# A change to a kernel

A Trainium2 kernel in raw Bass. Each change is traced through the code before it is run; then its result is given, and at the end why.

## The inputs

From the reference program:

~~~python
D_MODEL = 1024
BATCH = 1
SEQ = 256
DEPTH = 1
SSM_HEADS = 16
SSM_HEAD_DIM = 64
SSM_WIDTH = SSM_HEADS * SSM_HEAD_DIM
SSM_GROUPS = 2
SSM_STATE = 128
CONV_WIDTH = 4
CHUNK = 128
CONV_DIM = SSM_WIDTH + 2 * SSM_GROUPS * SSM_STATE
ATT_HEADS = 16
ATT_HEAD_DIM = 64
ATT_WIDTH = ATT_HEADS * ATT_HEAD_DIM
Q_BLOCK = 128
MIX_WIDTH = SSM_WIDTH + ATT_WIDTH
D_FF = 4 * D_MODEL
SPLITS = [SSM_WIDTH,
          SSM_WIDTH + CONV_DIM,
          SSM_WIDTH + CONV_DIM + SSM_HEADS,
          SSM_WIDTH + CONV_DIM + SSM_HEADS + ATT_WIDTH,
          SSM_WIDTH + CONV_DIM + SSM_HEADS + 2 * ATT_WIDTH,
          SSM_WIDTH + CONV_DIM + SSM_HEADS + 3 * ATT_WIDTH]
IN_COLS = SPLITS[-1] + ATT_HEADS
DEEPNORM_ALPHA = (2.0 * DEPTH) ** 0.25
DEEPNORM_BETA = (8.0 * DEPTH) ** -0.25
LN_EPS = 1e-5
RMS_EPS = 1e-5
DEPTH_2 = 2
N_MIXERS = 4
N_MEM = 256
EPS = 1e-6
NEG = -1e30
D_FF_2 = ((8 * D_MODEL // 3 + 255) // 256) * 256
POOL_WINDOWS = (2, 4, 8, 16)
NSA_HEADS = 16
def setup_inputs(seed=0):
    out = dict(first_inputs(seed))
    for name, value in second_inputs(seed + 1).items():
        if name != "x":
            out[name + "_2"] = value
    return out
def setup_inputs(seed=0):
    import zlib
    import numpy as np
    out = dict(_drawn_inputs(seed))
    spreads = {}
    factors = {'b_ada': 3.237,
     'conv_b': 8.0,
     'ssm_norm_w': 3.103,
     'attn_norm_w': 3.121,
     'ln1_b': 5.349,
     'ln2_b': 5.633,
     'ffn1_norm_2': 5.324,
     'mix_norm_2': 3.997,
     'xattn_norm_2': 8.0,
     'mem_norm_2': 8.0,
     'ffn2_norm_2': 6.377,
     'pool_b_2': 3.204,
     'nsa_cmp_pos_2': 2.68,
     'final_norm_2': 2.804}
    for name, (base, spread) in spreads.items():
        noise = np.random.default_rng([zlib.crc32(name.encode()), seed]).standard_normal(out[name].shape)
        drawn = base * np.exp(spread * noise) if base else spread * noise
        out[name] = __import__('jax').numpy.asarray(drawn.astype(out[name].dtype))
    for name, factor in factors.items():
        out[name] = (out[name] * factor).astype(out[name].dtype)
    return out
~~~

## The kernel

This version passes the check below. Parts that the changes do not touch are left out, as marked.

~~~python
from contextlib import ExitStack
import concourse.bass as bass
from concourse import mybir
F32 = mybir.dt.float32
F32R = mybir.dt.float32r
ACT = mybir.ActivationFunctionType
ALU = mybir.AluOpType
AX = mybir.AxisListType
P = 128
S = 256
D = 1024
KC = D // P
H = 16
HD = 64
XH = 4
G_KV = 4
NCMP = (S - 32) // 16 + 1
GB = G_KV * NCMP
HB = 8 * NCMP
CMP_J = 16
HID1 = 4 * D // P
HID2 = 22
RING = 4
SLOT = 2048
AHEAD = 2
# ... lines 26 to 36 left out
_FFN = lambda l, f: [(f"f{f}in{l}", HID2, SLOT), (f"f{f}out{l}", 16, 11 * P)]
_XMEM = lambda l: [(f"xk{l}", 4, SLOT), (f"xv{l}", 4, SLOT)]
_PIECES = {"xk1a": ("xk1", 0), "xk1b": ("xk1", 1), "xk1c": ("xk1", 2)}
_XATTN = lambda l: [(f"xq{l}", 4, SLOT), (f"xo{l}", 4, SLOT)]
STAGES = (_XMEM(0) + [("dtf", 1, 256), ("xbc", 6, SLOT), ("z", 4, SLOT), ("q", 4, SLOT),
                      ("k", 4, SLOT), ("v", 4, SLOT), ("wouta", 4, SLOT), ("woutb", 4, SLOT),
# ... lines 43 to 50 stand in the diff
    "att": ([("fox", 32), ("xa0", 8), ("nsw", 64), ("xa1", 8)],
            {k: None for k in ("qk", "l", "p", "tp", "pt", "pv")} | {"o": 4}),
    "res": ([("wout", 1), ("ln1", 1), ("ffout", 1), ("ln2", 1), ("f1out0", 1), ("pool", 1), ("xo0", 1),
             ("f2out0", 1), ("f1out1", 1), ("no", 1), ("xo1", 1), ("f2out1", 1)],
            {"hi": 8, "lo": 8, "sq": 8, "acc": 8, "mean": 1, "root": 1}),
# ... lines 56 to 81 left out
        self.name, self.slots, self.size, self.n0, self.j0 = name, slots, size, n0, j0
# ... lines 83 to 91 left out
def build(nc, w, xT_d, memT_d, par_d, rows_d, cond_d, out_d):
    st = plan()
    split_order = [(s, k) for s in st.values() for k in range(s.slots)]
# ... lines 95 to 97 left out
    with ctx:
# ... lines 99 to 104 left out
        w_lo = [sb(f"w_lo{b}", [P, SLOT], F32R) for b in range(RING)]
        w_hi = [sb(f"w_hi{b}", [P, SLOT], F32R) for b in range(RING)]
        X = sb("X", [P, KC, S])
        x_hi = sb("x_hi", [P, KC, S], F32R)
        x_lo = sb("x_lo", [P, KC, S], F32R)
        memN = sb("memN", [P, KC, S])
        par = sb("par", [P, NPAR])
        rows = sb("rows", [P, 64])
        ident = sb("ident", [P, P])
# ... lines 114 to 118 left out
        zero = sb("zero", [P, 1])
        early = sb("early", [P, 1])
# ... lines 121 to 127 left out
        RT = sb("RT", [P, 2])
# ... lines 129 to 139 left out
        KD = sb("KD", [P, G_KV, 2, NCMP])
# ... lines 141 to 170 left out
        HG = place("HG", [P, 2, 60], F32, 10)
# ... lines 172 to 177 left out
        AO = place("AO", [P, 2, D], F32, 72)
# ... lines 179 to 194 left out
        qT = place("qT", [P, KC, S], F32, 16)
# ... lines 196 to 199 left out
        kw = place("kw", [P, 2, G_KV, S], F32, 32)
# ... lines 201 to 204 left out
        bk = place("bk", [P, CMP_J, G_KV, NCMP], F32, 56)
# ... lines 206 to 210 left out
        HX = place("HX", [P, 2, HB], F32, 54)
        VB = place("VB", [P, 512], F32, 56)
        GH = [place(f"GH{b}", [GB, 256], F32, 58 + b) for b in range(2)]
# ... lines 214 to 222 left out
        G = [pb(f"G{b}") for b in range(2)]
        L = [pb(f"L{b}") for b in range(2)]
        T = [pb(f"T{b}") for b in range(2)]
        O = [pb(f"O{b}") for b in range(2)]
# ... lines 227 to 230 left out
        def q(name):
            key = SHARED[name][0] if name in SHARED else name.replace(".", "_")
            if key not in sems:
                sems[key] = sem(key)
            return sems[key]
# ... lines 236 to 240 left out
        s_mm = sem("s_mm")
        s_ev = [sem(f"s_ev{b}") for b in range(2)]
# ... lines 243 to 251 left out
            if k >= MOD_LATE:
                k -= MOD_LATE
                return mod_w3[k % 2], (6 + k % 2, 16 * (k // 2 + 1))
            k -= MOD_FIRST
            return mod_w2[k % 2], (4 + k % 2, 16 * (k // 2 + 1))
# ... lines 257 to 262 stand in the diff
        def turn_of(attention_name, step):
            starts = turn_starts(attention_name)
            for turn in range(len(starts) - 1):
                if starts[turn] <= step < starts[turn + 1]:
                    return turn, step - starts[turn], starts[turn + 1] - starts[turn]
            return None, 0, 0
        def quarters(attention_name, step, first):
            turn, part, steps = turn_of(attention_name, step)
# ... lines 271 to 275 left out
        def pc(name, k=0):
            return par[:, COL[name] + k:COL[name] + k + 1]
# ... lines 278 to 286 left out
        def taken(eng, j, i=0, groups=4):
            eng.wait_ge(s_ev[j % 2], j // 2 + 1 + i * (groups // 2))
# ... lines 289 to 293 left out
        def h8(ap):
            return ap.rearrange("p (h d) -> p h d", h=8)
        block = ctx.enter_context(nc.Block())
        @block.sync
        def _(sp):
            sp.dma_start(memN[:], memT_d).then_inc(q("mem_in"), 16)
# ... lines 300 to 334 left out
        def _(pe):
            mm = nc.tensor.matmul
            def mm3(out, l_hi, l_lo, r_hi, r_lo, start, stop):
                mm(out, l_hi, r_hi, start=start, stop=False)
                mm(out, l_hi, r_lo, start=False, stop=False)
                return mm(out, l_lo, r_hi, start=False, stop=stop)
            def slot_begins(s, slot, j, i, groups):
                pe.wait_ge(s_lo, s.n0 + slot + 1 + i * RING)
# ... lines 343 to 349 stand in the diff
                wl = w_lo[n % RING][:, 0:kn * nf * P].rearrange("p (k f c) -> p k f c", k=kn, f=nf)
                by_input = [(f, k) for k in range(kn) for f in range(nf)]
                by_output = [(f, k) for f in range(nf) for k in range(kn)]
# ... lines 353 to 359 stand in the diff
                               stop and k == kn - 1 and not (ready and f < nf - 1))
                last.then_inc(s_mm, 1)
            def gemm_b(s, slot, j, x_h, x_l, width=256, ready=None, k0=0):
                n = s.n0 + slot
                slot_begins(s, slot, j, 0, 4)
                wh = w_hi[n % RING][:, 0:KC * width].rearrange("p (k c) -> p k c", k=KC)
                wl = w_lo[n % RING][:, 0:KC * width].rearrange("p (k c) -> p k c", k=KC)
                for t in range(2):
                    for k in range(KC):
                        if ready and t == 0:
                            pe.wait_ge(q(ready), nth(ready, k + 1))
                        tk = slice(t * P, t * P + P)
                        last = mm3(G[j % 2][:, t * width:(t + 1) * width], x_h[:, k0 + k, tk], x_l[:, k0 + k, tk],
                                   wh[:, k, :], wl[:, k, :], k == 0, k == KC - 1)
                last.then_inc(s_mm, 1)
            def share(attention_name, at_, x_h, x_l, ready=None):
                turn, part, steps = turn_of(attention_name, at_)
                if turn is None:
                    return
# ... lines 379 to 391 stand in the diff
                        last = mm3(G[j % 2][:, f * S:(f + 1) * S], x_h[:, k, c], x_l[:, k, c],
                                   wh[:, k, :], wl[:, k, :], k == 0, k == KC - 1)
                    else:
                        last = mm3(G[j % 2][:, f * S:(f + 1) * S], wh[:, k, c], wl[:, k, c],
                                   x_h[:, k, :], x_l[:, k, :], k == 0, k == KC - 1)
# ... lines 397 to 406 left out
            def shift(name, tiles):
                pe.wait_ge(q(name + ".xsum"), nth(name + ".xsum", tiles - 1))
                mm(L[0][:, 0:S], ones_d[:], acc[:], start=True, stop=True).then_inc(q(name + ".shift"), 1)
# ... lines 410 to 413 left out
            def filling(name, turn):
                s = st[name]
                wh = w_hi[s.n0 % RING][:, :].rearrange("p (k f c) -> p k f c", k=KC, f=2)
                wl = w_lo[s.n0 % RING][:, :].rearrange("p (k f c) -> p k f c", k=KC, f=2)
                done = [0]
                def triples(count):
                    if done[0] == 0:
                        slot_begins(s, 0, None, 0, 4)
                        if turn:
                            pe.wait_ge(q("k1_ev"), turn)
                        pe.wait_ge(q("m1.lo"), KC * (turn + 1))
# ... lines 425 to 432 left out
            def moments(name, s, nf, tiles, fill, rest_of_fill):
# ... lines 434 to 451 left out
                for ft in (KC - 2, KC - 1):
                    pe.wait_ge(q(name + ".sq8"), nth(name + ".sq8", ft + 1))
                    two = by_token(T[1], T8[:, ft, :], False, ft == KC - 1)
                two.then_inc(q(name + ".s2"), 1)
# ... lines 456 to 471 left out
            def attention(name, heads, hd, keys, qk, pv, beside=None):
                units = [(h, t) for h in range(heads) for t in range(2)]
                per = 512 // hd
                for step in range(len(units) + 3):
                    if step < len(units):
# ... lines 477 to 479 left out
                        qk(h, t, L[step % 2]).then_inc(q(name + ".qk"), 1)
# ... lines 481 to 602 left out
            for slot in range(4):
                gemm_a(s, slot, s.j0 + slot, hid_hi, hid_lo, k0=8, ready="foxt.lo" if slot == 0 else None,
                       between=(lambda: shift("wout", 4)) if slot == 2 else None)
            moments("wout", s, 2, 4, filling("xk1a", 0), 2 * KC - 6)
            def gemm_pair(s, ready, inside):
                for step in range(KC + 1):
                    for slot in range(2):
# ... lines 610 to 618 left out
                        wh = w_hi[n % RING][:, :].rearrange("p (k f c) -> p k f c", k=KC, f=2)
                        wl = w_lo[n % RING][:, :].rearrange("p (k f c) -> p k f c", k=KC, f=2)
# ... lines 621 to 639 left out
            def ffn_out(s, hidden, chunks, per_slot, shifted=None):
                kn = chunks // 2
                def tile_of(g, i=0, first=False, between=None):
                    for part in range(2):
                        if part == 1 and between:
                            between()
                        if first:
                            pe.wait_ge(q(hidden), nth(hidden, (part + 1) * kn // per_slot))
# ... lines 648 to 661 left out
            def norm_inside(slot, k):
                if (slot, k) == (0, KC - 1):
                    fill(2)
                    pe.wait_ge(q("ln2.acc"), nth("ln2.acc", KC))
                    by_token(T[0], acc, True, True).then_inc(q("ln2.mean"), 1)
# ... lines 667 to 678 left out
            def xattn(l, before):
                name = f"xa{l}"
                j = {x: st[f"x{x}{l}"].j0 for x in "qo"}
                for slot in range(4):
                    gemm_a(st[f"xq{l}"], slot, j["q"] + slot, x_hi, x_lo,
                           ready=before + ".lo" if slot == 0 else None)
# ... lines 685 to 688 left out
                def qk(h, t, bank):
# ... lines 690 to 694 left out
                transposes(name + "t", AO, lambda half: pe.wait_ge(q(name + ".o"), nth(name + ".o", 2 * half + 2)))
                for slot in range(4):
                    gemm_a(st[f"xo{l}"], slot, j["o"] + slot, hid_hi, hid_lo,
                           ready=name + "t.lo" if slot == 0 else None)
# ... lines 699 to 702 left out
            wh = w_hi[s.n0 % RING][:, :].rearrange("p (g k c) -> p g k c", g=4, k=2)
            wl = w_lo[s.n0 % RING][:, :].rearrange("p (g k c) -> p g k c", g=4, k=2)
            for g in range(4):
# ... lines 706 to 716 left out
                last.then_inc(q("pmix.mm") if g < 3 else s_mm, 1)
# ... lines 718 to 727 left out
            xattn(0, "pool")
            ffn(0, 2, "xo0")
            ffn(1, 1, "f2out0")
            for slot in range(4):
                gemm_a(st["nq"], slot, st["nq"].j0 + slot, x_hi, x_lo,
# ... lines 733 to 746 stand in the diff
                    wl = w_lo[n % RING][:, :].rearrange("p (k c) -> p k c", k=KC)
                    for k in range(KC):
# ... lines 749 to 778 stand in the diff
                for half in range(2):
# ... lines 780 to 786 stand in the diff
                        .then_inc(q("nc.pv"), 1)
            def qk_nsa(both, t, bank):
                branch, h = divmod(both, H)
                nk = P * (t + 1)
                return mm(bank[:, 0:nk], qT[:, h // 2, t * P:(t + 1) * P], (ks, kw)[branch][:, h % 2, h // 4, 0:nk],
                          start=True, stop=True)
# ... lines 793 to 799 stand in the diff
                      lambda step: share("nsw", step, x_hi, x_lo))
            gemm_b(st["xv1"], 3, st["xv1"].j0 + 3, x_hi, x_lo)
            transposes("nsat", AO, lambda half: pe.wait_ge(q("nsa.sum"), 6 + 2 * half))
            for slot in range(4):
                gemm_a(st["no"], slot, st["no"].j0 + slot, hid_hi, hid_lo,
                       ready="nsat.lo" if slot == 0 else None)
# ... lines 806 to 810 left out
            by_token(T[0], T8[:, KC - 1, :], False, True).then_inc(q("f2out1.mean"), 1)
# ... lines 812 to 816 left out
        def _(act):
            act_ = nc.scalar.activation
            own = Chain(act, "act_own")
            at = [0]
            def split(s, slot, i=0):
                n = s.n0 + slot
                act.wait_ge(s_load[n % RING], 16 * (n // RING + 1) + 16 * i)
                act_(w_hi[n % RING][:, 0:s.size], raw[n % RING][:, 0:s.size], ACT.Copy).then_inc(s_hi, 1)
            def splits_to(k):
                while at[0] <= min(k, len(split_order) - 1):
                    split(*split_order[at[0]])
                    at[0] += 1
            def result(s, slot, i=0):
                act.wait_ge(s_mm, s.n0 + slot + 1 + i * RING)
# ... lines 831 to 833 left out
            def copies(s, outs, func=ACT.Copy, scale=1.0):
                for slot in range(s.slots):
                    splits_to(s.n0 + slot + AHEAD)
                    result(s, slot)
                    act_(outs(slot), tiles2(G[(s.j0 + slot) % 2]), func, scale=scale).then_inc(s_ev[(s.j0 + slot) % 2], 1)
            def row_squares(name, src, junk):
# ... lines 840 to 843 left out
                act_(rtoks[:], rtok[:], ACT.Sqrt, bias=eps1[:], scale=1.0 / D).then_inc(q(name + ".root"), 1)
            def features_hi(name, chunk0, gain=None):
                for b in range(4):
                    act.wait_ge(q(name + ".tr"), nth(name + ".tr", b + 1))
                    for f in range(2):
                        ft = 2 * b + f
                        act_(hid_hi[:, chunk0 + ft, :], turn_bank[b][:, f * S:(f + 1) * S], ACT.Copy,
                             scale=pc(gain, ft) if gain else 1.0).then_inc(q(name + ".hi"), 1)
            def beside(attention_name, u, out):
# ... lines 853 to 859 stand in the diff
                        act.wait_ge(s_load[n % RING], 16 * (n // RING + 1))
                    last = act_(w_hi[n % RING][:, c], raw[n % RING][:, c], ACT.Copy)
                    if part == 3:
                        last.then_inc(s_hi, 1)
                        at[0] += 1
# ... lines 865 to 867 left out
            def take_mem(name, slot):
                j = st[name].j0 + slot
                result(st[name], slot)
                act_(mem_out(name, slot), tiles2(G[j % 2]), ACT.Copy).then_inc(s_ev[j % 2], 1)
# ... lines 872 to 882 left out
            def hi_and_squares(name, ft, gain, squares=True):
                if gain:
                    act_(x_hi[:, ft, :], X[:, ft, :], ACT.Copy, scale=pc(*gain(ft))).then_inc(q(name + ".hi"), 1)
# ... lines 886 to 898 left out
            def ffn_in(s, before, width, chunks):
                def slot_(slot, i=0):
                    j = s.j0 + slot
                    if chunks == 2:
                        result(s, slot, i)
                        act_(sg[slot % 2][:, :], G[j % 2][:, :], ACT.Relu).then_inc(s_ev[j % 2], 1)
# ... lines 905 to 909 left out
                    act_(hid_hi[:, bass.ds(c0, chunks), :], hb[slot % 2][:, 0:width].rearrange("p (k c) -> p k c", k=chunks),
                         ACT.Copy).then_inc(q(s.name + ".hi"), 1)
# ... lines 912 to 928 left out
            act_(T8[:], memN[:], ACT.Square).then_inc(q("mem.sq"), 1)
# ... lines 930 to 933 left out
            for ft in range(KC):
                act.wait_ge(q("mem0.t"), ft + 1)
                act_(mh[:, ft, :], T8[:, ft, :], ACT.Copy).then_inc(q("mem0.hi"), 1)
# ... lines 937 to 940 left out
            for ft in range(KC):
                act.wait_ge(q("h0.t"), ft + 1)
                act_(x_hi[:, ft, :], T8[:, ft, :], ACT.Copy).then_inc(q("h0.hi"), 1)
# ... lines 944 to 1054 left out
            def layer_norm(name, s, after, nf, per, tiles, fill, turn):
# ... lines 1056 to 1081 left out
                act_(k1[turn][:], tiles2(O[1]), ACT.Copy).then_inc(q("k1_ev"), 1)
            def after1(ft):
                if ft == 0:
                    act.wait_ge(q("ln1.mod"), 1)
                for dst in (x_hi, T8):
                    last = act_(dst[:, ft, :], X[:, ft, :], ACT.Identity, bias=ln_mod[:, 1, ft:ft + 1],
                                scale=ln_mod[:, 0, ft:ft + 1])
                last.then_inc(q("ln1.hi"), 1)
            def after2(ft):
                act_(x_hi[:, ft, :], X[:, ft, :], ACT.Identity, bias=lnf[:, 1, ft:ft + 1], scale=lnf[:, 0, ft:ft + 1])
                act_(X[:, ft, :], X[:, ft, :], ACT.Identity, bias=pc("ln2_b", ft), scale=pc("ln2_g", ft))\
                    .then_inc(q("ln2.hi"), 1)
                for done in (ft - 1,) if 0 < ft < KC - 1 else (ft - 1, ft) if ft else ():
                    act.wait_ge(q("ln2.hi"), nth("ln2.hi", done + 1))
# ... lines 1096 to 1121 left out
            for g in (0, 2):
                act.wait_ge(q("pmix.mm"), g + 1)
                for t in range(2):
                    last = act_(UT[:, t, g * S:(g + 1) * S], pool_bank[g][:, t * S:(t + 1) * S], ACT.Copy,
                                scale=RT[:, t:t + 1])
# ... lines 1127 to 1140 left out
            def both_halves(s, turn, dst, shift):
                taken(act, s.j0)
                if turn == 1:
                    act.wait_ge(q("nsa.blk"), 1)
                for half in range(2):
                    for to in range(2):
                        d_ = shift * to
                        a_, b_ = slice(half * 64, half * 64 + 64), slice(to * 64, to * 64 + 64)
                        last = act_(dst(to)[b_, half:G_KV:2, 0:S - d_], gu[turn % 2][a_, :, d_:S], ACT.Copy)
                last.then_inc(q("nsa.halves"), 1)
            def values(name, out):
# ... lines 1152 to 1154 left out
                if name == "nvs":
                    act.wait_ge(q("nsa.rt"), 1)
                for t in range(2):
                    last = act_(out[:, t, :], G[s.j0 % 2][:, t * 256:(t + 1) * 256], ACT.Copy, scale=RT[:, t:t + 1])
                last.then_inc(s_ev[s.j0 % 2], 1)
            for b, name in enumerate(("nkc", "nvc")):
                splits_to(st[name].n0 + AHEAD)
                both_halves(st[name], b, lambda to: Z, 1)
                splits_to(st[name].n0 + 1 + AHEAD)
                act.wait_ge(q("nsa.blk"), b + 1)
                if b == 0:
# ... lines 1166 to 1191 stand in the diff
            for k in range(2):
                last = act_(HX[:, k, :].rearrange("p (g h n) -> p g h n", g=G_KV, h=2),
# ... lines 1194 to 1216 stand in the diff
            take_mem("xv1", 3)
            features_hi("nsat", 0)
            residual("no", st["no"], lambda ft: ("xattn", 8 + ft), 2, 1)
            xattn(1, "no")
            ffn_in(st["f2in1"], "xo1", 256, 1)
# ... lines 1222 to 1225 left out
        def _(dve):
            v = nc.vector
            own = Chain(dve, "dve_own")
            at, mods = [0], [0]
            def modulation_half(k, f):
# ... lines 1231 to 1233 left out
                part = w_[:, f * D:(f + 1) * D]
# ... lines 1235 to 1243 left out
            def gated_update(s, g, nf, per, gate0):
# ... lines 1245 to 1250 left out
                last.then_inc(s_ev[j % 2], 1)
# ... lines 1252 to 1263 left out
            def splits_to(k):
                while at[0] <= min(k, len(split_order) - 1):
                    split(*split_order[at[0]])
                    at[0] += 1
            def result(s, slot, i=0):
                dve.wait_ge(s_mm, s.n0 + slot + 1 + i * RING)
            def splits_over(s):
                for slot in range(s.slots):
                    splits_to(s.n0 + slot + AHEAD)
# ... lines 1273 to 1281 left out
            def features_lo(name, chunk0, gain=None):
                for b in range(4):
                    dve.wait_ge(q(name + ".hi"), nth(name + ".hi", 2 * b + 2))
                    for f in range(2):
                        ft = 2 * b + f
                        v.scalar_tensor_tensor(hid_lo[:, chunk0 + ft, :], turn_bank[b][:, f * S:(f + 1) * S],
                                               pc(gain, ft) if gain else 1.0, hid_hi[:, chunk0 + ft, :].bitcast(F32),
                                               ALU.mult, ALU.subtract).then_inc(q(name + ".lo"), 1)
            def beside(attention_name, step):
# ... lines 1291 to 1297 stand in the diff
                        dve.wait_ge(s_hi, n + 1)
                    last = v.tensor_tensor(w_lo[n % RING][:, c], raw[n % RING][:, c], w_hi[n % RING][:, c].bitcast(F32),
                                           ALU.subtract)
                    if part == 3:
                        last.then_inc(s_lo, 1)
                        at[0] += 1
            def attention(name, heads, hd, keys, masks, base, take, beside_=lambda step: None):
                units = [(h, t) for h in range(heads) for t in range(2)]
                per = 512 // hd
                for step in range(len(units) + 3):
                    if step < len(units):
                        h, t = units[step]
                        nk, col = keys(t), base + t * heads + h
                        dve.wait_ge(q(name + ".qk"), nth(name + ".qk", step + 1))
                        if step >= 2:
                            dve.wait_ge(q(name + ".p"), nth(name + ".p", step - 1))
                        v.tensor_tensor_reduce(out=Lm[step % 2][:, 0:nk], in0=L[step % 2][:, 0:nk], in1=masks(t),
                                               scale=-1.0, scalar=3e38, op0=ALU.add, op1=ALU.min,
                                               accum_out=nmax[:, col:col + 1]).then_inc(q(name + ".l"), 1)
                    if 2 <= step <= len(units) + 1:
# ... lines 1318 to 1322 left out
                        if u >= 2:
                            dve.wait_ge(q(name + ".pv"), nth(name + ".pv", u - 1))
# ... lines 1325 to 1327 left out
                    for t in range(2):
                        if step > 2 and (step - 1 - t) % (2 * per) == 0:
# ... lines 1330 to 1332 left out
                            dve.wait_ge(q(name + ".pv"), nth(name + ".pv", 2 * per * (half + 1) - 1 + t))
# ... lines 1334 to 1347 left out
            def residual(name, s, nf, per, factor, gain):
                def lo(ft):
                    dve.wait_ge(q(name + ".hi"), nth(name + ".hi", ft + 1))
                    v.scalar_tensor_tensor(x_lo[:, ft, :], X[:, ft, :], pc(*gain(ft)), x_hi[:, ft, :].bitcast(F32),
                                           ALU.mult, ALU.subtract).then_inc(q(name + ".lo"), 1)
                for g in range(KC // nf):
# ... lines 1354 to 1369 left out
                    last.then_inc(q("pmix.u") if s.name == "pool" else s_ev[j % 2], 1)
# ... lines 1371 to 1376 left out
            def ffn_in(s, before, width, chunks, lead=RING, beside_=None):
                def lo(slot, i=0):
                    dve.wait_ge(q(s.name + ".hi"), nth(s.name + ".hi", slot + 1 + i * RING))
# ... lines 1380 to 1384 left out
                def slot_(slot, split_ahead, i=0):
                    j = s.j0 + slot
                    if chunks == 1:
                        result(s, slot, i)
                        v.tensor_tensor(gu[slot % 2][:], tiles2(G[j % 2]), bc(R[:].unsqueeze(1), [P, 2, S]), ALU.mult)\
                            .then_inc(s_ev[j % 2], 1)
# ... lines 1391 to 1428 left out
                v.scalar_tensor_tensor(T8[:, ft, :], memN[:, ft, :], pc("mem", ft), R[:], ALU.mult, ALU.mult)\
# ... lines 1430 to 1633 left out
            def lo1(ft):
                dve.wait_ge(q("ln1.hi"), nth("ln1.hi", ft + 1))
# ... lines 1636 to 1646 left out
            def lo2(ft):
                dve.wait_ge(q("ln2.hi"), nth("ln2.hi", ft + 1))
# ... lines 1649 to 1655 left out
            def scaled_queries(s, scale, before):
                for slot in range(4):
# ... lines 1658 to 1662 left out
                    v.scalar_tensor_tensor(qT[:, 2 * slot:2 * slot + 2, :], tiles2(G[j % 2]), scale,
                                           bc(R[:].unsqueeze(1), [P, 2, S]), ALU.mult, ALU.mult).then_inc(s_ev[j % 2], 1)
# ... lines 1665 to 1675 left out
            def pool_tokens(g):
                if g < 3:
                    dve.wait_ge(q("pmix.mm"), g + 1)
# ... lines 1679 to 1694 left out
            v.reciprocal(RT[:], RTs[:]).then_inc(q("nsa.rt"), 1)
            def scaled_keys(s, turn):
                if turn >= 2:
                    dve.wait_ge(q("nsa.halves"), turn - 1)
                result(s, 0)
                v.tensor_tensor(gu[turn % 2][:], tiles2(G[s.j0 % 2]), bc(R[:].unsqueeze(1), [P, 2, S]), ALU.mult)\
                    .then_inc(s_ev[s.j0 % 2], 1)
            for b, name in enumerate(("nkc", "nvc")):
# ... lines 1703 to 1706 left out
                dve.wait_ge(q("nsa.halves"), b + 1)
                Zr = Z[:, :, :].rearrange("p g (n s) -> p s g n", s=16)
                pos = COL["pos_k" if b == 0 else "pos_v"]
                for hj in range(2):
                    last = v.tensor_tensor(bk[:, 8 * hj:8 * hj + 8], Zr[:, 0:16:2, :, hj:hj + NCMP],
                                           bc(par[:, pos + 8 * hj:pos + 8 * hj + 8].unsqueeze(2).unsqueeze(3),
                                              [P, 8, G_KV, NCMP]), ALU.add)
                last.then_inc(q("nsa.blk"), 1)
# ... lines 1715 to 1731 stand in the diff
                own(v.tensor_tensor(rs[:, t], rs[:, t], g_, ALU.mult))
                if half:
                    dve.wait_ge(q("nsa.sum"), 2 * half + t - 1)
                v.tensor_tensor(h8(Ot[t][:]), h8(O[t][:, :]), heads8(rs[:, t]), ALU.mult).then_inc(q("nsw.o"), 1)
            dve.wait_ge(q("nsa.kc"), 2)
# ... lines 1737 to 1742 stand in the diff
                dve.wait_ge(q("nc.qk"), t + 1)
                own(v.tensor_tensor(heads(LC[:, t, :]), heads(L[t][:, 0:H * NCMP]),
                                    bc(cmask[:, t, :].unsqueeze(1), [P, H, NCMP]), ALU.add))
# ... lines 1746 to 1752 stand in the diff
                own(v.reciprocal(wc[:, t, :], wc[:, t, :]))
                own(v.tensor_tensor(wc[:, t, :].rearrange("p (two h) -> p two h", two=2),
                                    wc[:, t, :].rearrange("p (two h) -> p two h", two=2),
                                    gates[:, t, :].rearrange("p (h two b) -> p b two h", two=2, b=3)[:, 0], ALU.mult))
                if t == 0:
                    own(v.tensor_scalar(wc[:, t, :], wc[:, t, :], vis[:], None, ALU.mult))
                v.tensor_tensor(heads(LC[:, t, :]), heads(LC[:, t, :]), each(wc[:, t, :]), ALU.mult).then_inc(q("nc.w"), 1)
# ... lines 1760 to 1766 stand in the diff
            features_lo("nsat", 0)
            residual("no", st["no"], 2, 1, 1.0, lambda ft: ("xattn", 8 + ft))
            xattn(1, "no")
            ffn_in(st["f2in1"], "xo1", 256, 1)
            residual("f2out1", st["f2out1"], 1, 2, 0.5, None)
# ... lines 1772 to 1778 left out
        def _(pool):
# ... lines 1780 to 1784 left out
            def zeros(name, even, odd):
# ... lines 1786 to 1792 left out
                g_.nop().then_inc(q(name + ".zero"), 1)
# ... lines 1794 to 1840 left out
            def attention_bias():
                own(g_.memset(qz[0][HD:P], 1.0))
                own(g_.memset(qz[1][0:HD], 1.0))
                pool.wait_ge(q("fox.sum"), 1)
                for half in range(2):
                    g_.dma_start(kz[half][HD - half * HD:HD - half * HD + 1, :, :], cum[half:H:2, :])\
                        .then_inc(q("fox.bias"), 16)
# ... lines 1848 to 1853 left out
            pool.wait_ge(q("fox.tp"), nth("fox.tp", 2 * H))
# ... lines 1855 to 1880 left out
            def memory_lo(turn):
                for ft in range(KC):
                    pool.wait_ge(q("m1.hi"), KC * turn + ft + 1)
                    g_.tensor_tensor(m1l[turn][:, ft, :], m1f[turn][:, ft, :], m1h[turn][:, ft, :].bitcast(F32), ALU.subtract)\
                        .then_inc(q("m1.lo"), 1)
            def memory_keys_out(turn, fill):
                pool.wait_ge(q("k1_ev"), turn + 1)
                g_.dma_start(mem_k1[turn], k1[turn][:]).then_inc(q("k1_out"), 16)
# ... lines 1889 to 1912 left out
            squares("f2out0")
            squares("f1out1")
            pool.wait_ge(s_mm, st["f1out1"].n0 + 16)
            pool.wait_ge(q("k1_out"), 32)
            for turn in range(2):
# ... lines 1918 to 1924 stand in the diff
                pool.wait_ge(q("nsw.o"), nth("nsw.o", k + 1))
                view = AO[:, t, half * 512:(half + 1) * 512]
                if k >= 4:
                    pool.wait_ge(q("nsa.sum"), k - 3)
                g_.tensor_tensor(view, view, Ot[t][:], ALU.add).then_inc(q("nsa.sum"), 1)
# ... lines 1930 to 1957 left out
def lay_out(x):
# ... lines 1959 to 1978 left out
    nsa = g("nsa_w_in_2")[0]
# ... lines 1980 to 1989 left out
    w2k = np.transpose(w2[0], (1, 0, 2))
    pos = np.reshape(g("nsa_cmp_pos_2")[0], (2, CMP_J, P))
    parts = {"b_ada": _cols(g("b_ada")),
# ... lines 1993 to 2006 left out
def kernel(**inputs):
# ... lines 2008 to 2010 left out
    streams, x, mem, par, rows, cond = lay_out(inputs)
# ... lines 2012 to 2023 left out
~~~

## The check

Each version is built for the chip and then run in the instruction-level simulator with its race detector on. The run must end, and the outputs must be finite and agree with the reference within bounds. A version can fail by a data race, a semaphore race, a deadlock, NaN or inf, wrong values, a read of memory that it has not written, or a refusal by the build. The simulator fills memory that was never written with NaN and refuses most reads of bytes that still belong to an earlier tile.

## Change 1, to the kernel above

~~~diff
--- before.py
+++ after.py
@@ -43,8 +43,8 @@
                       ("xk1a", 1, SLOT), ("ffin", 16, SLOT), ("ffout", 16, SLOT), ("xk1b", 1, SLOT)]
           + _FFN(0, 1) + [("pool", 1, SLOT)] + _XATTN(0) + _FFN(0, 2)
           + _FFN(1, 1) + [("nq", 4, SLOT), ("nkc", 1, SLOT), ("nvs", 1, SLOT),
-                          ("nvc", 1, SLOT), ("nvw", 1, SLOT), ("nks", 1, SLOT),
-                          ("ng", 1, 384), ("nkw", 1, SLOT), ("cmpk", 2, SLOT),
+                          ("nvc", 1, SLOT), ("nvw", 1, SLOT), ("cmpk", 2, SLOT),
+                          ("nks", 1, SLOT), ("ng", 1, 384), ("nkw", 1, SLOT),
                           ("cmpv", 2, SLOT), ("xk1c", 2, SLOT), ("xv1", 4, SLOT), ("no", 4, SLOT)] + _XATTN(1) + _FFN(1, 2))
 MOD_SLOTS, MOD_FIRST, MOD_LATE = 24, 8, 20
 _FAMILIES = {
@@ -257,6 +257,8 @@
         beside_slots = {"fox": [("wouta", 0), ("wouta", 1), ("wouta", 2)],
                         "nsw": [("xv1", 0), ("xv1", 1), ("xv1", 2)]}
         beside_steps = {"fox": 2 * H, "nsw": 4 * H}
+        beside_ahead = {"fox": AHEAD, "nsw": 1}
+        beside_done = {"fox": 0, "nsw": 7}
         def turn_starts(attention_name):
             count = len(beside_slots[attention_name])
             return [beside_steps[attention_name] * k // count for k in range(count + 1)]
@@ -343,7 +345,7 @@
                 if j is not None and j >= 2:
                     pe.wait_ge(s_ev[j % 2], j // 2 + i * (groups // 2))
             def gemm_a(s, slot, j, x_h, x_l, kn=KC, nf=2, k0=0, start=True, stop=True,
-                       ready=None, i=0, groups=4, between=None):
+                       ready=None, i=0, groups=4, between=None, at=(1, 0)):
                 n = s.n0 + slot
                 slot_begins(s, slot, j if start else None, i, groups)
                 wh = w_hi[n % RING][:, 0:kn * nf * P].rearrange("p (k f c) -> p k f c", k=kn, f=nf)
@@ -353,7 +355,7 @@
                 for f, k in by_input if ready else by_output:
                     if ready and f == 0:
                         pe.wait_ge(q(ready), nth(ready, k + 1))
-                    if between and f == 1 and k == 0:
+                    if between and (f, k) == at:
                         between()
                     last = mm3(G[j % 2][:, f * S:f * S + S], wh[:, k, f, :], wl[:, k, f, :],
                                x_h[:, k0 + k, :], x_l[:, k0 + k, :], start and k == 0 and not (ready and f),
@@ -379,13 +381,14 @@
                 name, slot = beside_slots[attention_name][turn]
                 s, tokens_first = st[name], name == "xv1"
                 n, j = s.n0 + slot, s.j0 + slot
-                if part == 0:
+                done = beside_done[attention_name] if turn == 0 else 0
+                if part == 0 and not done:
                     slot_begins(s, slot, j, 0, 4)
                 if ready and at_ == 0:
                     pe.wait_ge(q(ready), nth(ready, KC))
                 wh = w_hi[n % RING][:, :].rearrange("p (k c) -> p k c", k=KC)
                 wl = w_lo[n % RING][:, :].rearrange("p (k c) -> p k c", k=KC)
-                for both in range(part * 2 * KC // steps, (part + 1) * 2 * KC // steps):
+                for both in range(done + part * (2 * KC - done) // steps, done + (part + 1) * (2 * KC - done) // steps):
                     f, k = divmod(both, KC)
                     c = slice(f * P, f * P + P)
                     if tokens_first:
@@ -733,14 +736,12 @@
                        ready="f1out1.lo" if slot == 0 else None)
                 if slot == 0:
                     mean("f1out1", L[0], by_token=True)
-            for keys_, values, width in (("nkc", "nvs", 256), ("nvc", "nvw", 256), ("nks", "ng", 48)):
+            for keys_, values in (("nkc", "nvs"), ("nvc", "nvw")):
                 gemm_a(st[keys_], 0, st[keys_].j0, x_hi, x_lo)
-                gemm_b(st[values], 0, st[values].j0, x_hi, x_lo, width=width)
-            gemm_a(st["nkw"], 0, st["nkw"].j0, x_hi, x_lo)
-            for b, name in enumerate(("cmpk", "cmpv")):
+                gemm_b(st[values], 0, st[values].j0, x_hi, x_lo)
+            def compression(b, s):
                 pe.wait_ge(q("nsa.bk"), b + 1)
                 for slot in range(2):
-                    s = st[name]
                     n = s.n0 + slot
                     slot_begins(s, slot, s.j0 if slot == 0 else None, 0, 4)
                     wh = w_hi[n % RING][:, :].rearrange("p (k c) -> p k c", k=KC)
@@ -749,30 +750,48 @@
                         last = mm3(G[s.j0 % 2][0:GB, 0:256], bk_hi[b][:, KC * slot + k, :], bk_lo[b][:, KC * slot + k, :],
                                    wh[:, k, :], wl[:, k, :], slot == 0 and k == 0, slot == 1 and k == KC - 1)
                     last.then_inc(s_mm, 1)
-            gemm_a(st["xk1c"], 0, st["xk1c"].j0, x_hi, x_lo, ready="mem1.lo")
             w2k = par[:, COL["w2k"]:COL["w2k"] + 256].rearrange("p (k c) -> p k c", k=2)
             w2v = par[:, COL["w2v"]:COL["w2v"] + 128].rearrange("p (k c) -> p k c", k=2)
-            for b, name in enumerate(("cmpk", "cmpv")):
-                taken(pe, st[name].j0)
+            def compressed_turned():
+                for b, name in enumerate(("cmpk", "cmpv")):
+                    taken(pe, st[name].j0)
+                    for k in range(2):
+                        last = nc.tensor.transpose(T[b][:, k * GB:(k + 1) * GB], GH[b][0:GB, k * P:(k + 1) * P],
+                                                   ident[0:GB, 0:GB])
+                    last.then_inc(q("nsa.ht"), 1)
+            def compressed_out():
+                pe.wait_ge(q("nsa.hx"), 1)
                 for k in range(2):
-                    last = nc.tensor.transpose(T[b][:, k * GB:(k + 1) * GB], GH[b][0:GB, k * P:(k + 1) * P],
-                                               ident[0:GB, 0:GB])
-                last.then_inc(q("nsa.ht"), 1)
-            pe.wait_ge(q("nsa.hx"), 1)
-            for k in range(2):
-                last = mm(T[0][:, 0:60], w2k[:, k, :], HG[:, k, :], start=k == 0, stop=k == 1)
-            last.then_inc(q("nsa.kc"), 1)
-            pe.wait_ge(q("nsa.hx"), 2)
-            for k in range(2):
-                last = mm(T[1][0:HB, 0:HD], HX[:, k, :], w2v[:, k, :], start=k == 0, stop=k == 1)
-            last.then_inc(q("nsa.kc"), 1)
-            pe.wait_ge(q("nsa.ready"), 1)
-            for t in range(2):
-                both = L[t][:, 0:H * NCMP].rearrange("p (two c n) -> p c two n", two=2, n=NCMP)
-                for c in range(KC):
-                    last = mm(both[:, c], qT[:, c, t * P:(t + 1) * P], KD[:, c // 2], start=True, stop=True)
-                last.then_inc(q("nc.qk"), 1)
-            gemm_a(st["xk1c"], 1, st["xk1c"].j0 + 1, x_hi, x_lo)
+                    last = mm(T[0][:, 0:60], w2k[:, k, :], HG[:, k, :], start=k == 0, stop=k == 1)
+                last.then_inc(q("nsa.kc"), 1)
+                pe.wait_ge(q("nsa.hx"), 2)
+                for k in range(2):
+                    last = mm(T[1][0:HB, 0:HD], HX[:, k, :], w2v[:, k, :], start=k == 0, stop=k == 1)
+                last.then_inc(q("nsa.kc"), 1)
+            def compressed_logits():
+                pe.wait_ge(q("nsa.ready"), 1)
+                for t in range(2):
+                    both = L[t][:, 0:H * NCMP].rearrange("p (two c n) -> p c two n", two=2, n=NCMP)
+                    for c in range(KC):
+                        last = mm(both[:, c], qT[:, c, t * P:(t + 1) * P], KD[:, c // 2], start=True, stop=True)
+                    last.then_inc(q("nc.qk"), 1)
+            def first_values(parts):
+                s = st["xv1"]
+                wh = w_hi[s.n0 % RING][:, :].rearrange("p (k c) -> p k c", k=KC)
+                wl = w_lo[s.n0 % RING][:, :].rearrange("p (k c) -> p k c", k=KC)
+                if parts[0] == 0:
+                    slot_begins(s, 0, s.j0, 0, 4)
+                for k in parts:
+                    mm3(G[s.j0 % 2][:, 0:S], x_hi[:, k, 0:P], x_lo[:, k, 0:P], wh[:, k, :], wl[:, k, :], k == 0, False)
+            compression(0, st["cmpk"])
+            gemm_a(st["nks"], 0, st["nks"].j0, x_hi, x_lo)
+            gemm_b(st["ng"], 0, st["ng"].j0, x_hi, x_lo, width=48)
+            gemm_a(st["nkw"], 0, st["nkw"].j0, x_hi, x_lo)
+            compression(1, st["cmpv"])
+            gemm_a(st["xk1c"], 0, st["xk1c"].j0, x_hi, x_lo, ready="mem1.lo", between=compressed_turned, at=(0, 4))
+            compressed_out()
+            gemm_a(st["xk1c"], 1, st["xk1c"].j0 + 1, x_hi, x_lo, between=compressed_logits, at=(0, 3))
+            first_values(range(0, 3))
             pe.wait_ge(q("nsa.vc"), 1)
             for t in range(2):
                 pe.wait_ge(q("nc.w"), t + 1)
@@ -780,7 +799,8 @@
                     last = nc.tensor.transpose(T[t][0:HB, half * P:(half + 1) * P],
                                                LC[:, t, half * HB:(half + 1) * HB], ident[:])
                 last.then_inc(q("nc.tp"), 1)
-            for t in range(2):
+            first_values(range(3, 7))
+            for t in (1, 0):
                 pe.wait_ge(q("nc.pt"), t + 1)
                 for half in range(2):
                     mm((O, L)[t][half][:, :], PT[t][0:HB, half, :], VB[0:HB, :], start=True, stop=True)\
@@ -793,7 +813,8 @@
             def pv_nsa(both, c):
                 branch, h = divmod(both, H)
                 return (vs, vw)[branch][:, c, (h // 4) * HD:(h // 4 + 1) * HD]
-            pe.wait_ge(q("nc.o"), 4)
+            pe.wait_ge(q("nc.o"), 2)
+            pe.wait_ge(q("nc.oo"), 2)
             pe.wait_ge(q("nsa.halves"), 4)
             pe.wait_ge(q("nsa.zero"), 2)
             attention("nsw", 2 * H, HD, lambda t: P * (t + 1), qk_nsa, pv_nsa,
@@ -853,7 +874,7 @@
                 turn, parts = quarters(attention_name, u, 0)
                 for part in parts:
                     name, slot = beside_slots[attention_name][turn]
-                    t, k = split_order[st[name].n0 + slot + AHEAD]
+                    t, k = split_order[st[name].n0 + slot + beside_ahead[attention_name]]
                     n, each = t.n0 + k, t.size // 4
                     c = slice(part * each, (part + 1) * each)
                     if part == 0:
@@ -1166,26 +1187,26 @@
                     act.wait_ge(q("k1_out"), 32)
                 act_(bk_hi[b][:], bk[:].rearrange("p j g n -> p j (g n)"), ACT.Copy).then_inc(q("nsa.bkh"), 1)
                 values(("nvs", "nvw")[b], (vs, vw)[b])
-            splits_to(st["nks"].n0 + AHEAD)
+            def hidden_units(b, s):
+                result(s, 1)
+                act_(GH[b][0:GB, :], G[s.j0 % 2][0:GB, 0:256], ACT.Gelu_apprx_tanh).then_inc(s_ev[s.j0 % 2], 1)
+            splits_to(st["ng"].n0)
+            hidden_units(0, st["cmpk"])
+            splits_to(st["nkw"].n0)
             both_halves(st["nks"], 2, lambda to: ks[:, to], 0)
+            splits_to(st["cmpv"].n0)
             s = st["ng"]
-            splits_to(s.n0 + AHEAD)
             result(s, 0)
             for t in range(2):
                 last = act_(gates[:, t, :], G[s.j0 % 2][:, t * 48:(t + 1) * 48], ACT.Sigmoid, scale=RT[:, t:t + 1])
             last.then_inc(s_ev[s.j0 % 2], 1)
-            splits_to(st["nkw"].n0 + AHEAD)
-            both_halves(st["nkw"], 3, lambda to: kw[:, to], 0)
-            for b, name in enumerate(("cmpk", "cmpv")):
-                s = st[name]
-                for slot in range(2):
-                    splits_to(s.n0 + slot + AHEAD)
-                if b == 0:
-                    for ft in range(KC):
-                        act_(x_hi[:, ft, :], memN[:, ft, :], ACT.Copy, scale=pc("mem", 8 + ft)).then_inc(q("mem1.hi"), 1)
-                result(s, 1)
-                act_(GH[b][0:GB, :], G[s.j0 % 2][0:GB, 0:256], ACT.Gelu_apprx_tanh).then_inc(s_ev[s.j0 % 2], 1)
-            splits_to(st["xk1c"].n0 + AHEAD)
+            act_(early[:], zero[:], ACT.Gelu_apprx_tanh)
+            splits_to(st["xk1c"].n0)
+            result(st["nkw"], 0)
+            for ft in range(KC):
+                act_(x_hi[:, ft, :], memN[:, ft, :], ACT.Copy, scale=pc("mem", 8 + ft)).then_inc(q("mem1.hi"), 1)
+            splits_to(st["xk1c"].n0 + 1)
+            hidden_units(1, st["cmpv"])
             act.wait_ge(q("nsa.ht"), 1)
             act_(HG[:], T[0][:, 0:2 * GB].rearrange("p (k n) -> p k n", k=2), ACT.Copy).then_inc(q("nsa.hx"), 1)
             act.wait_ge(q("nsa.ht"), 2)
@@ -1194,23 +1215,23 @@
                             bc(T[1][:, k * GB:(k + 1) * GB].rearrange("p (g n) -> p g n", g=G_KV).unsqueeze(2),
                                [P, G_KV, 2, NCMP]), ACT.Copy)
             last.then_inc(q("nsa.hx"), 1)
+            act_(early[:], zero[:], ACT.Exp)
             act.wait_ge(q("nsa.kc"), 1)
             for half in range(2):
                 rows_ = slice(half * HD, half * HD + HD)
                 last = act_(KD[rows_, :, half], T[0][rows_, 0:GB].rearrange("p (g n) -> p g n", g=G_KV), ACT.Copy)
             last.then_inc(q("nsa.ready"), 1)
             take_mem("xk1c", 0)
-            splits_to(st["xk1c"].n0 + 1 + AHEAD)
+            splits_to(st["xv1"].n0)
+            both_halves(st["nkw"], 3, lambda to: kw[:, to], 0)
             for t in range(2):
                 act.wait_ge(q("nc.l"), t + 1)
                 act_(LC[:, t, :], LC[:, t, :], ACT.Exp).then_inc(q("nc.p"), 1)
-            for t in range(2):
-                for half in range(2):
-                    if t == 0 and half == 0:
-                        take_mem("xk1c", 1)
-                    act.wait_ge(q("nc.pv"), 2 * t + half + 1)
-                    act_(AO[:, t, :].rearrange("p (h two d) -> p two h d", two=2, d=HD)[:, half], h8((O, L)[t][half][:, :]),
-                         ACT.Copy).then_inc(q("nc.o"), 1)
+            take_mem("xk1c", 1)
+            for half in range(2):
+                act.wait_ge(q("nc.pv"), half + 1)
+                act_(AO[:, 1, :].rearrange("p (h two d) -> p two h d", two=2, d=HD)[:, half], h8(L[half][:, :]),
+                     ACT.Copy).then_inc(q("nc.o"), 1)
             attention("nsw", 2 * H, lambda t: P * (t + 1), 32,
                       lambda u: beside("nsw", u, True))
             splits_to(st["xv1"].n0 + 3 + AHEAD)
@@ -1291,7 +1312,7 @@
                 turn, parts = quarters(attention_name, step, 4)
                 for part in parts:
                     name, slot = beside_slots[attention_name][turn]
-                    t, k = split_order[st[name].n0 + slot + AHEAD]
+                    t, k = split_order[st[name].n0 + slot + beside_ahead[attention_name]]
                     n, each = t.n0 + k, t.size // 4
                     c = slice(part * each, (part + 1) * each)
                     if part == 0:
@@ -1715,17 +1736,16 @@
                 dve.wait_ge(q("nsa.bkh"), b + 1)
                 v.tensor_tensor(bk_lo[b][:], bk[:].rearrange("p j g n -> p j (g n)"), bk_hi[b][:].bitcast(F32),
                                 ALU.subtract).then_inc(q("nsa.bk"), 1)
-            for b, name in enumerate(("nks", "nkw")):
-                splits_to(st[name].n0 + AHEAD)
-                scaled_keys(st[name], 2 + b)
-                splits_to(st["ng"].n0 + AHEAD)
-            splits_over(st["cmpk"])
+            splits_to(st["nkw"].n0)
+            scaled_keys(st["nks"], 2)
+            splits_to(st["cmpv"].n0 + 1)
+            scaled_keys(st["nkw"], 3)
+            splits_to(st["xk1c"].n0)
             for ft in range(KC):
                 dve.wait_ge(q("mem1.hi"), ft + 1)
                 v.scalar_tensor_tensor(x_lo[:, ft, :], memN[:, ft, :], pc("mem", 8 + ft), x_hi[:, ft, :].bitcast(F32),
                                        ALU.mult, ALU.subtract).then_inc(q("mem1.lo"), 1)
-            splits_over(st["cmpv"])
-            splits_to(st["xk1c"].n0 + AHEAD)
+            splits_to(st["xk1c"].n0 + 1)
             def gated_take(half, t):
                 branch, part = divmod(half, 2)
                 g_ = gates[:, t, 24 * part + branch + 1:24 * part + 24:3]
@@ -1737,6 +1757,7 @@
             v.tensor_tensor(h8(VB[0:HB, :]), bc(T[1][0:HB, 0:HD].unsqueeze(1), [HB, 8, HD]),
                             bc(own_rows[0:HB, :].unsqueeze(2), [HB, 8, HD]), ALU.mult)\
                 .then_inc(q("nsa.vc"), 1)
+            splits_to(st["xv1"].n0)
             heads = lambda ap: ap.rearrange("p (h n) -> p h n", h=H)
             each = lambda ap: bc(ap.unsqueeze(2), [P, H, NCMP])
             for t in range(2):
@@ -1746,7 +1767,6 @@
                 own(v.tensor_reduce(out=wc[:, t, :], in_=heads(LC[:, t, :]), op=ALU.max, axis=AX.X))
                 v.tensor_tensor(heads(LC[:, t, :]), heads(LC[:, t, :]), each(wc[:, t, :]), ALU.subtract)\
                     .then_inc(q("nc.l"), 1)
-            splits_to(st["xk1c"].n0 + 1 + AHEAD)
             for t in range(2):
                 dve.wait_ge(q("nc.p"), t + 1)
                 own(v.tensor_reduce(out=wc[:, t, :], in_=heads(LC[:, t, :]), op=ALU.add, axis=AX.X))
@@ -1760,7 +1780,11 @@
             for t in range(2):
                 dve.wait_ge(q("nc.tp"), t + 1)
                 v.tensor_copy(PT[t][0:HB, :, :], T[t][0:HB, 0:2 * P].rearrange("p (c n) -> p c n", c=2)).then_inc(q("nc.pt"), 1)
-            dve.wait_ge(q("nc.o"), 4)
+            for half in range(2):
+                dve.wait_ge(q("nc.pv"), half + 3)
+                v.tensor_copy(AO[:, 0, :].rearrange("p (h two d) -> p two h d", two=2, d=HD)[:, half], h8(O[half][:, :]))\
+                    .then_inc(q("nc.oo"), 1)
+            dve.wait_ge(q("nc.o"), 2)
             attention("nsw", 2 * H, HD, lambda t: P * (t + 1), causal, 32, gated_take,
                       lambda step: beside("nsw", step))
             splits_to(st["xv1"].n0 + 3 + AHEAD)
@@ -1918,7 +1942,8 @@
                 g_.dma_start(Xk[:, 2 * turn:2 * turn + 2, :], mem_k1[turn]).then_inc(q("k1_back"), 16)
             zeros("nsa", ks[:, 0], ks[:, 1])
             zeros("nsa", kw[:, 0], kw[:, 1])
-            pool.wait_ge(q("nc.o"), 4)
+            pool.wait_ge(q("nc.o"), 2)
+            pool.wait_ge(q("nc.oo"), 2)
             for k in range(8):
                 half, t = divmod(k, 2)
                 half %= 2
~~~

### Trace

1. Hunks in order.
- `STAGES`: `cmpk` moves before `nks`. With nq at N, the slots are nkc N+4, nvs 5, nvc 6, nvw 7, cmpk 8–9, nks 10, ng 11, nkw 12, cmpv 13–14, xk1c 15–16, xv1 17–20. If a compression takes one result number, the relative j are nvc 6, nvw 7, cmpk 8, nks 9, ng 10, nkw 11, cmpv 12, xk1c 13–14, xv1 15.
- `beside_ahead`, `beside_done`: nsw splits one slot ahead, and its first turn starts at product 7.
- `gemm_a` gains `at`; `share` gains `done`.
- PE: compressions are reordered, small products nest in the xk1c gemms, `first_values` is added, and pv runs t=1 then t=0 into L, then O.
- The pre-nsw wait on `nc.o` 4 becomes `nc.o` 2 plus `nc.oo` 2, on PE, DVE and Pool.
- ACT: `hidden_units(0)` moves before the nks halves, the nkw halves move late, and table warmers write `early`.
- DVE: splits move, and it takes O into `AO[:, 0]`.

2. Ring reuse on ACT. Split n overwrites slot n-4, so s_mm >= n-3 is needed.
- Splits 10 and 11 come after `values` of nvw. Its visible copy reads nvw's G, so slot 7 is finished.
- Split 12 follows `result(cmpk, 1)`, s_mm >= 10. Split 13 overwrites 9, which the same wait covers.
- Splits 14 and 15 follow `result(ng)`, >= 12. Split 16 follows nkw, >= 13.
- Split 17 follows `take_mem("xk1c", 0)`, >= 16.
Every distance holds.

3. Ring reuse on DVE. Does `splits_to(st["nkw"].n0)` overwrite w_lo of slot 8 with only nvc awaited? A low split reads w_hi and must wait for s_hi, as `dve.wait_ge(s_hi, n + 1)` shows in `beside`. ACT issues high split 12 only after s_mm >= 10, so the order passes through s_hi.

4. Is there a cycle at split 12? ACT needs cmpk done. PE needs `nsa.bk` 1 and low splits 8 and 9, which DVE issues before low split 12. ng (j 10) needs cmpk's s_ev from `hidden_units(0)`, which precedes the `result(ng)` wait. nkw (j 11) needs DVE's nks take; cmpv (j 12) needs the ACT sigmoid. No cycle.

5. Nested products. `compressed_turned` at (0, 4) waits for cmpv's s_ev. ACT gives it after the eight mem1.hi copies and split 16, with no wait on xk1c. `compressed_out` writes T[0] and T[1] only after `nsa.hx` 1 and 2, which follow ACT's reads. `compressed_logits` at (0, 3) of `by_output` needs `nsa.ready`, which ACT raises before `take_mem("xk1c", 0)`. G, T and L are different banks, so the open G group keeps its bits.

6. `first_values`: k 0..2, then 3..6, seven products for f=0. `share` starts at 7; its last bound is 7+9=16. Product 7 is f=0, k=7; product 8 is f=1, k=0 with start, after f=0 is complete. Its PE waits are s_lo for slot 17, given by DVE after VB, and the xk1c slot 0 take. Neither waits for `nc.tp`.

7. pv order. t=1 waits for `nc.pt` 2 and gives nc.pv 1 and 2 in L; ACT waits for half+1 and reads L. t=0 gives 3 and 4 in O; DVE waits for half+3. Writing L comes after DVE read the logits (`nc.w` through `nc.pt`). AO halves have separate writers; Pool waits for both semaphores. Closed.

8. nsw splits: turns 0, 1, 2 start at steps 0, 21, 42 and split slots 18, 19, 20. They overwrite 14, 15, 16, all finished by `take_mem("xk1c", 1)`. PE needs slot 18 at step 21. The placement inside `quarters` is left out; its turn comes from `turn_of`, so turn 0 ends by step 20.

9. Early GH[0] write. What bytes does it own? Offsets in `place` fit KiB: VB is 2048 bytes at 56 and GH[0] follows at 58. `bk` is [P, 16, 4, 15] F32, 3840 bytes a partition, at 56: it covers 56 to 59.75 KiB. GH[0] is 1024 bytes at 58, on partitions 0..59. It lies inside `bk`.

10. Last reader of `bk`. In turn b=1, ACT copies `bk` to `bk_hi[1]` and increments nsa.bkh; DVE waits for 2 and then reads `bk` for `bk_lo[1]`, incrementing `nsa.bk` to 2. Must this read end before ACT writes GH[0]? Before the change, PE ran nks ahead of cmpk, and `scaled_keys(nks)` comes after the `bk_lo[1]` read on DVE. ACT passed `both_halves(nks)` and its `taken` wait before GH[0]. That chain closed it.

11. The new chain. ACT runs `bk_hi[1]`, `values` of nvw, splits 10–11, `result(cmpk, 1)`, then the GH[0] write. PE's `compression(0, ...)` waits for `nsa.bk` >= 1, which is turn 0's, not 2. Its s_ev wait is for nvc (j 6), taken by `scaled_keys` before nvc's `bk` is built. Only low splits 8 and 9 remain as a DVE edge.

12. Where does DVE issue low split 9? Lines 1703–1706, at the head of the loop body, are left out. ACT's matching turn has `splits_to(st[name].n0 + AHEAD)` and `splits_to(st[name].n0 + 1 + AHEAD)`, reaching 8 and 9 for nvc. If DVE mirrors this, low split 9 precedes the `bk_lo[1]` read, and s_mm >= 10 says nothing of it. If DVE stops earlier, split 9 falls in `splits_to(nkw.n0)`, after the read, and the order closes. The mirror is likelier, since PE, ACT and DVE pace splits alike elsewhere. The Trainium skill's architecture page says engines run in parallel and synchronize only through semaphores, so ACT's write would be unordered with DVE's read.

13. GH[1] at 59: compression 1 waits for `nsa.bk` 2, so its write is ordered. VB follows nsa.kc 2 and is safe too.

14. Late `both_halves(nkw, 3)`: gu[1] now stays live across HG, HX and the DVE writes of VB and LC. The places of gu and LC are left out, so nothing is concluded. nsw waits for `nsa.halves` 4. x_hi and x_lo are rewritten after nkw's s_mm >= 13, by direct waits on both engines.

15. Weighing. No cycle, wrong index or illegal operand appears in the printed lines. The riskiest access is ACT's write of GH[0] over `bk` while DVE may still read it for `bk_lo[1]`; the old closing edge through nks is gone, and `nsa.bk` >= 1 does not replace it. It hinges on hidden split placement, most likely the racy one. The forecast is a data race in SBUF, with a pass as the alternative.

Verdict before the run: it fails with a data race (chance of passing: 35 in 100).

### Result

The version failed with a data race.

~~~text
RaceCondition: Single-core race (core 0)
WRITE(GH0) without proper synchronization with prior op READ(bk) which is DVE instruction #1089, but this WRITE is only synchronized with DVE instructions through #1088.
Prior Instruction I-14564 : DVE TensorTensor wait:S[nsa_bkh]>=2 out=[dt.float32r@bk_lo1_set:[[960, 128], [1, 960]]] in=[dt.float32@bk_set:[[960, 128], [1, 960]], dt.float32@bk_hi1_set:[[960, 128], [1, 960]]] op=AluOpType.subtract  update:S[nsa_bk]++1
Current Instruction I-11997 : ACT Activation wait:S[s_mm]>=206 out=[dt.float32@GH0_set:[[256, 60], [1, 256]]] in=[dt.float32@G1_set:[[512, 60], [1, 256]], 0, 1, 0] func=ActivationFunctionType.Gelu_apprx_tanh  update:S[s_ev1]++1
~~~

## Trying a fix

Steps 9 to 12 found this: Activation I-11997 writes GH0 while DVE TensorTensor I-14564, DVE instruction #1089, may still read bk for bk_lo1; the order stops at #1088. ACT must wait for nsa.bk 2 before GH[0]; on PE, that wait would also hold compression 0.

~~~diff
--- before.py
+++ after.py
@@ -1189,4 +1189,5 @@
                 values(("nvs", "nvw")[b], (vs, vw)[b])
             def hidden_units(b, s):
+                act.wait_ge(q("nsa.bk"), 2)
                 result(s, 1)
                 act_(GH[b][0:GB, :], G[s.j0 % 2][0:GB, 0:256], ACT.Gelu_apprx_tanh).then_inc(s_ev[s.j0 % 2], 1)
~~~

The second nsa.bk increment is attached to the racing read, so the wait orders GH[0] directly after it; GH[1] already has this order. No cycle appears: ACT raises nsa.bkh 2 and finishes the nvw values first, and DVE needs nothing from hidden_units before that read. The remaining risk is a hidden second fault, chiefly the longer life of gu[1] against tiles whose places are left out. A pass is likelier than not. Chance of passing: 70 in 100.

The patched version passed the check.

The pass confirms that ordering the write after the second increment is enough, and that this wait closes no cycle; the patched version was not run on a chip. The patch cures the fault. It takes away the overlap of the first Gelu with the second `bk_lo` subtraction, which was the race itself. For b = 1 the wait repeats an order that compression 1 already has. That DVE needs nothing from `hidden_units` before the read rested partly on left-out lines.

## Why change 1 failed

Bytes that two tiles share may be rewritten by another engine than the last reader's only after a wait that covers that reader's own increment or one ordered after that reader; the message names the reader that no wait covered. In the passing kernel PE's cmpk product followed nks, and `both_halves(st["nks"], 2, ...)` on ACT waited for `scaled_keys`, issued after that reader. The Trainium skill's architecture overview calls unsynced access to the same memory a real hazard, so a chip could compute a wrong `bk_lo[1]`; not run.

The trace in hindsight. The forecast was right, by the right cause. Steps 9 to 11 decided it. Step 12 rested on left-out DVE lines and guessed that low split 9 precedes the `bk_lo[1]` read; the message supports this, since ACT's order stops just before that read. Step 8 left the placement inside `quarters` open, and step 14 the places of gu and LC; the patched version keeps both as they were, so in the simulator neither fails. One detail of step 1 is false: DVE's wait before nsw becomes `nc.o` 2 alone, and only PE and Pool wait for both. The forecast does not rest on it. Step 12 also counts PE among the engines that pace splits; ACT and DVE write the splits, and PE only waits for them.

To carry over. When a reordering moves a write earlier into memory overlaid on another buffer, find that buffer's last reader on each engine and a semaphore value that this reader, or an instruction ordered after it, gives. A wait for the first of two increments does not cover the second turn's read.
